# A change to a kernel

A Trainium2 kernel in raw Bass. Each change is traced through the code before it is run; then its result is given, and at the end why.

## The inputs

From the reference program:

~~~python
D_MODEL = 1024
BATCH = 1
SEQ = 1024
DEPTH = 1
DEC_BATCH = 8
DEC_SEQ = 16
PAST_LEN = 1024
CHUNK = 64
GMLP_CHUNK = 128
GMLP_WIDTH = D_MODEL // 2
GMLP_HEADS = 4
GMLP_HEAD_DIM = GMLP_WIDTH // GMLP_HEADS
SSM_WIDTH = D_MODEL - GMLP_WIDTH
SSM_GROUP = 16
SSM_GROUPS = SSM_WIDTH // SSM_GROUP
SSM_STATE = 64
MIX_WIDTH = GMLP_WIDTH + SSM_WIDTH
IN_WIDTH = 2 * GMLP_WIDTH + SSM_WIDTH
N_EXPERTS = 16
N_EXPERT_GROUPS = 4
EXPERTS_PER_GROUP = N_EXPERTS // N_EXPERT_GROUPS
TOP_K = 2
D_EXPERT = D_MODEL // 2
EPS = 1e-6
DT_MIN = 1e-3
DT_MAX = 1e-1
kernel_name = 'hybrid_gmlp_s5_moe_stream_step'
F32 = jnp.float32
~~~

The reference program's inputs, by name, type and shape:

~~~text
x_prompt: float32 [1, 1024, 1024]
x_sample: float32 [8, 16, 1024]
c_prompt: float32 [1, 1024]
c_sample: float32 [8, 1024]
state_s5_re: float32 [1, 8, 32, 64]
state_s5_im: float32 [1, 8, 32, 64]
w_ada: float32 [1, 1024, 6144]
b_ada: float32 [1, 6144]
g_norm_mix: float32 [1, 1024]
g_norm_ffn: float32 [1, 1024]
w_in: float32 [1, 1024, 1536]
gmlp_v_gain: float32 [1, 512]
gmlp_w_spatial: float32 [1, 4, 128, 128]
gmlp_b_spatial: float32 [1, 4, 128]
s5_a_re: float32 [1, 32, 64]
s5_a_im: float32 [1, 32, 64]
s5_log_dt: float32 [1, 32]
s5_b_re: float32 [1, 32, 64, 16]
s5_b_im: float32 [1, 32, 64, 16]
s5_c_re: float32 [1, 32, 16, 64]
s5_c_im: float32 [1, 32, 16, 64]
s5_d: float32 [1, 32, 16]
s5_w_glu: float32 [1, 512, 512]
s5_b_glu: float32 [1, 512]
w_out: float32 [1, 1024, 1024]
w_router: float32 [1024, 16]
b_router: float32 [16]
w_gate: float32 [1, 16, 1024, 512]
w_up: float32 [1, 16, 1024, 512]
w_down: float32 [1, 16, 512, 1024]
g_final: float32 [1024]
~~~

## The kernel

This version passes the check below. Parts that the changes do not touch are left out, as marked.

~~~python
import math
from contextlib import ExitStack
import concourse.bass as bass
from concourse import mybir
ALU = mybir.AluOpType
ACT = mybir.ActivationFunctionType
AX = mybir.AxisListType
F32 = mybir.dt.float32
I32 = mybir.dt.int32
BF16 = mybir.dt.bfloat16
F32R = mybir.dt.float32r
P = 128
D = 1024
KD = D // P
SEQ, DB, DS = 1024, 8, 16
NT = (SEQ + DB * DS) // P
# ... lines 17 to 22 stand in the diff
SG, SQ, SS = 32, 16, 64
PR = SG // 2
L = 8
CH = TOK // L
CP = SEQ // L
SB = 2
NE, NG, EG = 16, 4, 4
DE = D // 2
KE = DE // P
BN = 192
# ... lines 33 to 35 left out
EXTRA = 2 * TOK // (BN + 1)
MAXB = NE + EXTRA
# ... lines 38 to 44 left out
def hybrid_step(nc, x_prompt, x_sample, c_prompt, c_sample, state_re, state_im, w_ada, b_ada, g_mix, g_ffn,
# ... lines 46 to 49 left out
    with ctx:
        def sb(name, shape, dt=F32):
            return ctx.enter_context(nc.sbuf_tensor(name, shape, dt))
# ... lines 53 to 68 left out
        def area(region, start, *shape, parts=P):
            n = math.prod(shape)
            a = off[region] + start
            flat = arena[0:parts, a:a + n]
            if len(shape) == 1:
                return flat
            names = ["i", "j", "k", "l"][:len(shape)]
            return flat.rearrange("p (" + " ".join(names) + ") -> p " + " ".join(names),
                                  **dict(zip(names[1:], shape[1:])))
# ... lines 78 to 85 left out
        ubT = area("RD", 0, 2, L, CH)
        U = area("RE", 0, SG, CH)
        yT = area("RE", 0, KG, L * CH)
        W = area("RF", 0, 2, PR, L + 1, SQ)
# ... lines 90 to 100 stand in the diff
        vgain = area("RD", 1536, GW)
# ... lines 102 to 111 stand in the diff
        gnat = area("RT", 0, 2, SB, L, SQ)
        gt = area("RD", 1536, 2, SB, P)
# ... lines 114 to 137 left out
        wv_raw, wv_lo = rounded("wv_raw", "RW", 8192, KD, 512, dt=F32), rounded("wv_lo", "RW", 8192, KD, 512)
        wv_hi = rounded("wv_hi", "RB", 0, KD, 512)
# ... lines 140 to 154 left out
        ident = sb("ident", [P, P])
        tri = sb("tri", [P, P], BF16)
        ones = sb("ones", [P, P], BF16)
        modT = sb("modT", [P, 48, NC])
# ... lines 159 to 165 stand in the diff
        aT = sb("aT", [P, 2, PR])
        h0 = sb("h0", [P, 2, DB, PR])
        q = sb("q", [P, 24, PR])
        qi = sb("qi", [P, PR], I32)
        bb = sb("bb", [P, 2, PR, SQ])
        dq = sb("dq", [SQ, SG])
# ... lines 172 to 174 left out
        wr = sb("wr", [P, KD, NE])
        brt = sb("brt", [P, NE])
        mv = sb("mv", [P, NT, 2])
        small = area("RC", 2304, 20, NT)
        ohb = sb("ohb", [P, NT, NE], BF16)
        ebase = sb("ebase", [P, NE])
# ... lines 181 to 189 stand in the diff
        tab = sb("tab", [1, 32], I32)
        nblk = sb("nblk", [1, 2], I32)
        idx = sb("idx", [HB, 2], I32)
        eps = sb("eps", [P, 1])
        b64 = area("RC", 2560, 32, parts=1)
        at_place = area("RT", 0, NT * BN).bitcast(BF16).rearrange("p (j n) -> p j n", n=BN)
        in_block = area("RG", D, 2 * NT, MAXB)
        num = area("RG", 2 * D, 2 * NT * MAXB).bitcast(BF16).rearrange("p (r j n) -> p r j n", r=2, n=MAXB)
# ... lines 198 to 211 stand in the diff
                 "dt_in mg_in stats_v std_v mod_all").split()
        S = {n: sem(n) for n in names}
        LDS = [sem(f"ld_slice{n}") for n in range(SLOTS)]
        block = ctx.enter_context(nc.Block())
        def chained(eng, s):
            count = [0]
            def link(ins):
                count[0] += 1
                ins.then_inc(s, 1)
                eng.wait_ge(s, count[0])
# ... lines 222 to 228 left out
        LDW = [S["ld_w0"], S["ld_w1"], S["ld_w2"]]
        assert [place[item] % 3 for item in (("glu", 0), ("out", 0), ("out", 1), ("in", 1))] == [0, 1, 2, 2]
        def arrived(eng, item):
            n = place[item]
            eng.wait_ge(LDW[n % 3], 16 * (n // 3 + 1))
            return ring[:, n % 3]
        def ada_bank(c):
            return B[(4 if c < 4 else 0) + c % 2]
        x_rows = x_prompt[0].rearrange("(t p) d -> t p d", p=P)
        xs_rows = x_sample.rearrange("b s d -> (b s) d")
        def x_tile(t):
# ... lines 240 to 248 stand in the diff
        def _(sp):
            sp.dma_start(rows[0:8, 0], c_prompt.rearrange("a (k p) -> (a k) p", p=P)).then_inc(S["ld_vec"], 16)
            sp.dma_start(rows[8:72, 0], c_sample.rearrange("a (k p) -> (a k) p", p=P)).then_inc(S["ld_vec"], 16)
            for n in range(3):
                kind, c = ORDER[n]
                sp.dma_start(ring[:, n], cols(WSRC[kind], c)).then_inc(LDW[n], 16)
                if n == 0:
                    sp.dma_start(rows[0:48, 1], b_ada.rearrange("a (k p) -> (a k) p", p=P)).then_inc(S["ld_mlp"], 16)
                    sp.dma_start(rows[48:56, 1], g_mix.rearrange("a (k p) -> (a k) p", p=P)).then_inc(S["ld_mlp"], 16)
                    sp.dma_start(rows[56:64, 1], g_ffn.rearrange("a (k p) -> (a k) p", p=P)).then_inc(S["ld_mlp"], 16)
                    sp.dma_start(rows[64:68, 1], b_glu.rearrange("a (k p) -> (a k) p", p=P)).then_inc(S["ld_mlp"], 16)
            for n in range(3, len(ORDER)):
                if n == place["ada", 5]:
                    sp.wait_ge(S["kt_done"], 1)
                    sp.wait_ge(S["zeroed"], 1)
                    for s in range(L):
                        sp.dma_start(MT[SQ * s:SQ * s + SQ, :, SQ * s:P], KT[:, :, 0:P - SQ * s]).then_inc(S["mt_placed"], 16)
# ... lines 266 to 272 left out
                dst = {"glu": ring[:, n % 3, 0:4], "out": wo_raw[c % 2][:, :, :]}.get(kind, ring[:, n % 3])
                if (kind, c) == ("in", 1):
                    dst = wv_raw[:, :, :]
# ... lines 276 to 281 left out
            def slices(e, used):
                for n, (kind, f) in enumerate(SLICE_ORDER):
# ... lines 284 to 287 left out
                    else:
                        w = w_gate if kind == "gate" else w_up
                        src = w[0, e].rearrange("a (k p) n -> p (a k) n", p=P)[:, :, P * f:P * f + P]
# ... lines 291 to 293 left out
            sp.wait_ge(S["list_sb"], 1)
            sp.dma_start(list_d.rearrange("(b n) a -> b (n a)", n=BN), list_i).then_inc(S["list_out"], 16)
            sp.wait_ge(S["tab_done"], 1)
# ... lines 297 to 300 left out
            for t in range(NT):
                sp.wait_ge(S["fin_done"], t + 1)
                dst = y_prompt[0].rearrange("(t p) d -> t p d", p=P)[t] if t < TP else y_sample.rearrange("b s d -> (b s) d")
                sp.dma_start(dst, fin[:, t % 4]).then_inc(S[f"y_done{t % 4}"], 16)
# ... lines 305 to 307 left out
            sp.wait_ge(S["v_out"], 16)
        @block.gpsimd
# ... lines 310 to 315 stand in the diff
            g.memset(eps[:, :], EPS).then_inc(S["consts"], 1)
            g.memset(ones[:, :], 1.0).then_inc(S["consts"], 1)
# ... lines 318 to 340 stand in the diff
                if s == 0:
                    gp.wait_ge(S["xt_ps"], NT)
# ... lines 343 to 361 left out
            gp.wait_ge(S["g_ps"], PR // SB)
            g.memset(wS, 0.0).then_inc(S["ws_zero"], 1)
# ... lines 364 to 369 stand in the diff
            gp.wait_ge(S["list_out"], 16)
            gp.wait_ge(S["h2_out0"], 16 * 5)
            gp.wait_ge(S["h2_out1"], 16 * 4)
            def rows_of_block(first):
                gp.dma_start(idx[:, :], list_d[first].rearrange("(h p) a -> p (h a)", p=HB)).then_inc(S["idx_in"], 16)
            def gather_rows():
                for h in range(2):
                    gp.indirect_dma_start(out=XR[:, h], out_offset=None, in_=h2_d,
                                          in_offset=bass.IndirectOffsetOnAxis(ap=idx[:, h:h + 1], axis=0)).then_inc(S["rows_in"], 16)
            rows_of_block(slice(0, BN))
            gp.wait_ge(S["idx_in"], 16)
            gather_rows()
            gp.wait_ge(S["rows_in"], 32)
            gp.wait_ge(S["tab_done"], 1)
# ... lines 384 to 388 left out
                gp.sem_inc(S["idx_seen"], 1)
# ... lines 390 to 393 left out
            gp.sem_inc(S["idx_seen"], 1)
            gp.wait_ge(S["w_used"], SLOTS * n_blocks)
            gp.sem_inc(S["idx_seen"], 1)
# ... lines 397 to 404 left out
            gp.wait_ge(S["ld_gain"], 48)
# ... lines 406 to 409 left out
                g.tensor_tensor(fin[:, t % 4], fin[:, t % 4], gfin, ALU.mult).then_inc(S["fin_done"], 1)
        @block.scalar
# ... lines 412 to 456 stand in the diff
                act.wait_ge(S["xt_ps"], t + 1)
                if t < TP:
                    for k in range(4, KD):
                        last = a.activation(hT[:, k, P * t:P * t + P], B[2 * (t % 2) + k // 4][:, P * (k % 4):P * (k % 4) + P],
# ... lines 461 to 479 stand in the diff
                if t >= 2:
                    act.wait_ge(S["v_ps"], t - 1)
                a.copy(hm_hi[:, t % 2], hT[:, :, P * t:P * t + P]).then_inc(S["hmh_done"], 1)
            for n in range(12):
# ... lines 484 to 487 left out
                a.copy(ubT[:, j % 2, :, 48 * tb:48 * tb + 48],
                       B[4 + n % 4][:, 0:384].rearrange("p (c s) -> p s c", s=L)).then_inc(S["ub_sb"], 1)
# ... lines 490 to 502 stand in the diff
            for n in range(SG // 8):
                act.wait_ge(S["kt_ps"], n + 1)
# ... lines 505 to 513 left out
            act.dma_start(vgain, v_gain[0].partition_broadcast(P)).then_inc(S["ld_gain"], 16)
            act.dma_start(bsp, b_sp[0].partition_broadcast(P)).then_inc(S["ld_gain"], 16)
# ... lines 516 to 597 left out
            def h2_columns(t):
                act.wait_ge(S["h2t_ps"], t + 1)
                if t >= 2:
                    act.wait_ge(S["lg_ps"], t - 1)
                for h in range(2):
                    last = a.copy(h2T[:, t % 2, 4 * h:4 * h + 4], B[h][:, :].rearrange("p (k m) -> p k m", k=4))
                last.then_inc(S["h2t_sb"], 1)
                act.dma_start(h2_d[P * t:P * t + P], h2r[:, t % 2]).then_inc(S[f"h2_out{t % 2}"], 16)
            for t in range(NT):
                act.wait_ge(S["x1_done"], t + 1)
                lk(a.activation(junk_h, X1[:, t], ACT.Square, accum_out=st[:, 0, t:t + 1]))
                a.activation(st[:, 1, t:t + 1], st[:, 0, t:t + 1], ACT.Sqrt, scale=1.0 / D, bias=eps[:, 0:1]).then_inc(S["ss_done"], 1)
# ... lines 610 to 612 left out
                    m_high(t + 2)
            h2_columns(NT - 1)
# ... lines 615 to 621 stand in the diff
                for h in range(2):
                    last = a.copy(gfb[:, n - 6, 512 * h:512 * h + 512], B[4 + 2 * (n % 2) + h][:, :])
                last.then_inc(S["bc_sb"], 1)
            def high_parts(i, *slots):
                for n in slots:
                    act.wait_ge(LDS[n], 16 * i + 16)
                    a.copy(w_hi[n], w_raw[n]).then_inc(S["hi_done"], 1)
            act.wait_ge(S["h2_out0"], 16 * 5)
            act.wait_ge(S["h2_out1"], 16 * 4)
            high_parts(0, *range(8))
            act.wait_ge(S["tab_done"], 1)
            n_blocks = act.value_load(nblk[0:1, 0:1], min_val=NE, max_val=NE + EXTRA)
            last_block = act.value_load(nblk[0:1, 1:2], min_val=NE - 1, max_val=NE + EXTRA - 1)
            def rows_to_columns(i, h):
                act.wait_ge(S["xt2_ps"], 2 * i + h + 1)
# ... lines 637 to 668 left out
            for t in range(NT):
                act.wait_ge(S["fin_ss"], t + 1)
                lk(a.activation(junk_h, X1[:, t], ACT.Square, accum_out=st[:, 0, t:t + 1]))
                a.activation(st[:, 1, t:t + 1], st[:, 0, t:t + 1], ACT.Sqrt, scale=1.0 / D, bias=eps[:, 0:1]).then_inc(S["fin_rs"], 1)
# ... lines 673 to 677 left out
                a.activation(fin[:, t % 4], X1[:, t], ACT.Copy, scale=st[:, 4, t:t + 1]).then_inc(S["fin_scaled"], 1)
        @block.tensor
        def _(pe):
            T = nc.tensor
            pe.wait_ge(S["consts"], 1)
            pe.wait_ge(S["ld_vec"], 16 * 2)
            T.transpose(B[0][:, 128:200], rows[0:72, 0], ident[0:72, 0:72]).then_inc(S["cols_t"], 1)
            def modulation(c):
                w = arrived(pe, ("ada", c))
# ... lines 687 to 698 stand in the diff
                    last = T.transpose(B[banks + k // 4][:, P * (k % 4):P * (k % 4) + P], x[:, P * k:P * k + P], ident[:, :])
                return last
            def x_turned(t):
                pe.wait_ge(S["x_norm"], t + 1)
                if t >= 2:
# ... lines 704 to 718 stand in the diff
            modulation_turned(1)
            x_turned(1)
            modulation(3)
            modulation_turned(2)
# ... lines 723 to 745 stand in the diff
                    last = T.matmul(B[4 + n % 4][:, 0:384], w[:, k, P * j:P * j + P], hT[:, k, 384 * tb:384 * tb + 384],
                                    start=(k == 0), stop=(k == KD - 1))
# ... lines 748 to 751 left out
            pe.wait_ge(S["w_table"], 1)
# ... lines 753 to 851 left out
            def spread(n, src, first, own, banks=0):
                if n >= 2:
                    pe.wait_ge(S["bc_sb"], min(n - 1, 6))
                if n % 2:
                    pe.wait_ge(S["wide_in"], n // 2 + 1)
                for k in range(KD):
                    col = src[:, first + k]
                    wide = col[:, 0:1].to_broadcast([P, P]) if n % 2 == 0 else own[:, P * k:P * k + P]
                    last = T.transpose(B[banks + 2 * (n % 2) + k // 4][:, P * (k % 4):P * (k % 4) + P], wide, ident[:, :])
                last.then_inc(S["bc_ps"], 1)
# ... lines 862 to 877 left out
            pe.wait_ge(S["bc_sb"], 6)
            pe.wait_ge(S["sig_sb"], 16)
            def h2_turn(t):
                pe.wait_ge(S["h2_rows"], t + 1)
                if t:
                    pe.wait_ge(S["h2t_sb"], t)
# ... lines 884 to 889 stand in the diff
            for t in range(NT):
                for h in range(2):
                    n = 2 * t + h
                    if n >= 4:
                        pe.wait_ge(S["wo_used"], n - 3)
                    pe.wait_ge(S["ml_done"], t + 1)
                    if t == 0:
                        pe.wait_ge(S["wo_lo_done"], 4 + 4 * h)
# ... lines 898 to 903 left out
                    last.then_inc(S["wo_ps"], 1)
# ... lines 905 to 908 left out
            pe.wait_ge(S["wo_ps"], 2 * NT)
# ... lines 910 to 913 left out
            router(NT - 1)
            pe.wait_ge(S["wo_used"], 2 * NT)
# ... lines 916 to 936 stand in the diff
            n_blocks = pe.value_load(nblk[0:1, 0:1], min_val=NE, max_val=NE + EXTRA)
            last_block = pe.value_load(nblk[0:1, 1:2], min_val=NE - 1, max_val=NE + EXTRA - 1)
            def turn_rows(i):
                pe.wait_ge(S["rows_in"], 32 * i + 32)
                for h in range(2):
# ... lines 942 to 944 left out
                    last.then_inc(S["xt2_ps"], 1)
            turn_rows(0)
            pe.wait_ge(S["xt2_ps"], 2)
# ... lines 948 to 951 left out
            def block_on_pe(i, more):
# ... lines 953 to 963 left out
                for f in range(KE):
# ... lines 965 to 980 left out
                    if f == 1 and more:
                        pe.wait_ge(S["xt2_ps"], 2 * i + 4)
# ... lines 983 to 987 left out
        def _(dve):
            v = nc.vector
# ... lines 990 to 997 stand in the diff
                lk(tt(o[0], t[0], t[1], ALU.subtract))
# ... lines 999 to 1001 left out
            def modulation(c):
                dve.wait_ge(S["ada_ps"], c + 1)
                tt(modT[:, 4 * c:4 * c + 4], ada_bank(c)[:, 0:4 * NC].rearrange("p (j c) -> p j c", j=4),
                   vecT[:, 4 * c:4 * c + 4].unsqueeze(2).to_broadcast([P, 4, NC]), ALU.add).then_inc(S["ada_sb"], 1)
            def x_normalised(t):
                dve.wait_ge(S["sq_done"], t + 1)
                lk(v.reciprocal(st[:, 4, t:t + 1], st[:, 1, t:t + 1]))
                v.tensor_scalar(xin[t % 8], xin[t % 8], st[:, 4, t:t + 1], None, ALU.mult).then_inc(S["x_norm"], 1)
            x_normalised(0)
            x_normalised(1)
            dve.wait_ge(S["cond_done"], 2)
# ... lines 1013 to 1019 left out
            for t in range(NT):
                dve.wait_ge(S["xt_ps"], t + 1)
# ... lines 1022 to 1026 left out
                else:
                    for k in range(KD):
                        src = B[2 * (t % 2) + k // 4][:, P * (k % 4):P * (k % 4) + P].rearrange("p (b s) -> p b s", b=DB)
                        o = hT[:, k, P * t:P * t + P].rearrange("p (b s) -> p b s", b=DB)
                        lk(tt(o, src, Am[:, k, 1:NC].unsqueeze(2).to_broadcast([P, DB, DS]), ALU.mult))
                        last = tt(o, o, modT[:, k, 1:NC].unsqueeze(2).to_broadcast([P, DB, DS]), ALU.add)
# ... lines 1033 to 1040 stand in the diff
            lk(v.tensor_copy(qi[:, :], q[:, 10]))
            lk(v.tensor_copy(q[:, 10], qi[:, :]))
# ... lines 1043 to 1048 left out
            wrap(q[:, 3])
            lk(v.tensor_scalar(q[:, 7], q[:, 3], PI / 2, None, ALU.add))
# ... lines 1051 to 1057 stand in the diff
            lk(tt(LP[:, 1, :, 1], q[:, 4], q[:, 8], ALU.mult))
            n = 1
            while n < L:
# ... lines 1061 to 1105 left out
            lk(tt(W[:, 0], wtmp, wtmp2, ALU.subtract))
            lk(tt(wtmp, lam[1], cx[0], ALU.mult))
# ... lines 1108 to 1116 stand in the diff
            for r in range(2):
                dve.wait_ge(S[f"ub_out{r}"], 16 * KG // 2)
# ... lines 1119 to 1125 stand in the diff
            for t in range(NT):
                if t + 2 < NT:
# ... lines 1128 to 1133 left out
            dve.wait_ge(S["ld_gain"], 32)
# ... lines 1135 to 1208 left out
            for t in range(NT):
# ... lines 1210 to 1212 left out
                src = B[t % 2][:, :]
# ... lines 1214 to 1245 left out
            for t in range(NT):
# ... lines 1247 to 1264 left out
                tt(h2r[:, t % 2], h2r[:, t % 2], bc[:, 2 + c], ALU.add).then_inc(S["h2_rows"], 1)
                if t + 2 < NT:
                    m_low(t + 2)
            def low_parts(i, *slots):
                for n in slots:
                    dve.wait_ge(S["hi_done"], SLOTS * i + n + 1)
                    tt(w_lo[n], w_raw[n], w_hi[n], ALU.subtract).then_inc(S["lo_done"], 1)
            dve.wait_ge(S["lg_ps"], NT)
            dve.wait_ge(S["v_out"], 16)
            r3 = [rt[:, n].rearrange("p (t e) -> p t e", e=NE) for n in range(16)]
            r4 = [rt[:, n].rearrange("p (g e) -> p g e", e=EG) for n in range(16)]
            n9 = small[:, 0:8]
            col = lambda n: n9[:, n]
            spread = lambda x: x.unsqueeze(2).to_broadcast([P, NT, NE])
# ... lines 1279 to 1285 stand in the diff
            lk(tt(r3[1], r3[1], spread(col(1)), ALU.mult))
            def rank(o, x, t, w):
# ... lines 1288 to 1302 left out
            gsel = g1f.unsqueeze(2).to_broadcast([P, NT * NG, EG])
            lk(v.tensor_scalar(rt[:, 6], rt[:, 2], 0.5, None, ALU.is_lt))
# ... lines 1305 to 1313 stand in the diff
            for r in range(2, ROUNDS):
                lk(v.tensor_scalar(cum, cnt, r * BN + 0.5, None, ALU.is_gt))
# ... lines 1316 to 1331 left out
            by = lambda x, n: x.unsqueeze(2).to_broadcast([P, 2 * NT, n])
            of = lambda x, n: x.unsqueeze(1).to_broadcast([P, 2 * NT, n])
            lk(tt(in_block, by(pos, MAXB), of(firsts[:, :], MAXB), ALU.is_ge))
            lk(v.tensor_reduce(blk, in_block, AX.X, ALU.add))
# ... lines 1336 to 1347 stand in the diff
            for k in range(2):
                lk(tt(rt[:, 8], rt[:, 6 + k], rt[:, 1], ALU.mult))
                lk(v.tensor_reduce(col(2 + k), r3[8], AX.X, ALU.add))
# ... lines 1351 to 1362 left out
            v.tensor_copy(nblk[:, :], shift[0:1, 0:2]).then_inc(S["tab_done"], 1)
# ... lines 1364 to 1456 left out
~~~

## The check

Each version is built for the chip and then run in the instruction-level simulator with its race detector on. The run must end, and the outputs must be finite and agree with the reference within bounds. A version can fail by a data race, a semaphore race, a deadlock, NaN or inf, wrong values, a read of memory that it has not written, or a refusal by the build. The simulator fills memory that was never written with NaN and refuses most reads of bytes that still belong to an earlier tile.

## Change 1, to the kernel above

~~~diff
--- before.py
+++ after.py
@@ -17,6 +17,7 @@
 TP = SEQ // P
 TOK = NT * P
 NC = 1 + DB
+CG = 32
 GW = D // 2
 GH = 4
 KG = GW // P
@@ -90,11 +91,14 @@
         X1 = area("RE", 0, NT, D)
         MT = area("RG", 0, SG, P)
         xin = [area(r, D * n, D) for r, n in (("RT", 0), ("RT", 1), ("RC", 0), ("RC", 1), ("RE", 0), ("RE", 1), ("RE", 2), ("RE", 3))]
-        rows = area("RB", 0, 2, P)
-        arow = area("RB", 256, 2, P)
-        srow = area("RB", 512, 2, P)
-        crow = area("RB", 768, 4, P)
-        wsrow = area("RB", 1280, GH, P)
+        rows = area("RF", 0, 2, P)
+        arow = area("RF", 256, 2, P)
+        srow = area("RF", 512, 2, P)
+        crow = area("RF", 768, 4, P)
+        wsrow = area("RF", 1280, GH, P)
+        dtrow = area("RF", 2304, 2, SS)
+        dtnat = area("RF", 2432, 2)
+        dqnat = area("RF", 2436, SQ)
         junk_x = area("RB", 2304, 512).bitcast(BF16)
         junk_h = area("RT", 2048, 512).bitcast(BF16)
         zf = area("RD", 2048, 256)
@@ -102,10 +106,10 @@
         bsp = area("RD", 512, GH, P)
         smp = area("RT", 1024, 6, PR, DB)
         cc = area("RT", 2048, 2, PR, SQ)
-        arows = area("RD", 1024, 512, parts=NC)
+        arows = area("RD", 1024, 512)
         EH = area("RT", 512, 2, PR, SS)
         wS = area("RT", 0, GH, P)
-        bnat = area("RB", 1792, 2, PR, SQ)
+        bnat = area("RF", 1792, 2, PR, SQ)
         wtmp = area("RC", 0, 2, PR, L + 1, SQ)[:, 0]
         wtmp2 = area("RC", 2304, PR, L + 1, SQ)
         KT = area("RE", 0, SG, P, parts=SQ)
@@ -159,7 +163,9 @@
         Am = sb("Am", [P, KD, NC])
         Af = sb("Af", [P, KD, NC])
         vecT = sb("vecT", [P, 68])
-        cT = sb("cT", [P, NC, KD])
+        early = sb("early", [P, KD * CG])
+        cT = early[:, :].rearrange("p (k c) -> p k c", k=KD)
+        sel = sb("sel", [P, NC])
         wT = sb("wT", [P, GH, P])
         LP = sb("LP", [P, 2, PR, L + 1])
         LR = sb("LR", [P, 2, PR, L])
@@ -181,9 +187,7 @@
         iot = sb("iot", [1, EXTRA])
         etab = sb("etab", [1, NE])
         lst = sb("lst", [P, 2, NT], I32)
-        blocks = sb("blocks", [P, MAXB])
-        firsts = sb("firsts", [P, MAXB])
-        places = sb("places", [P, BN])
+        places, blocks, firsts = early[:, 0:BN], early[:, BN:BN + MAXB], early[:, BN + MAXB:BN + 2 * MAXB]
         tok_low = sb("tok_low", [P, 1])
         tok_high = sb("tok_high", [P, 2, NT])
         gates = sb("gates", [P, 2, NT])
@@ -198,14 +202,14 @@
         blk = area("RG", 3 * D, 2 * NT)
         list_i = area("RG", 3 * D + 64, BN, parts=MAXB).bitcast(I32)
         B = [ctx.enter_context(nc.psum_tensor(f"bank{i}", [P, 512], F32)) for i in range(8)]
-        names = ("ys_zero idx_seen wide_in ws_zero ld_gain ld_vec ld_s5 ld_c ld_mlp ld_x0 ld_x1 ld_x2 ld_x3 ld_w0 "
+        names = ("dt_wide route_dve route_pe ld_ws ys_zero idx_seen wide_in ws_zero ld_gain ld_vec ld_s5 ld_c ld_mlp ld_x0 ld_x1 ld_x2 ld_x3 ld_w0 "
                  "ld_w1 ld_w2 ld_xres consts zeroed cols_t cond_t s5_t ws_t vec_t cond_done w_table kt_ps kt_sb "
                  "kt_done mt_placed ada_rows ada_ps ada_sb am_done sq_done x_norm xt_ps ht_sb_v ht_sb_s ring_used "
                  "ub_ps ub_sb ub_out0 ub_out1 u_in v_ps v_gelu v_done v_out uu_ps u_sb e_done g_nat g_ps g_sb "
                  "v5_ps v5_used h_done ws_done mix_ps mix_sb y_ps y_sb y_out y_in glu_ps sig_sb b_done bc_ps "
-                 "bc_sb wo_ps wo_used x1_done ss_done h2_rows h2_out0 h2_out1 h2t_ps h2t_sb lg_ps exp_done e_in "
-                 "wv_hi_done wv_lo_done hmh_done hml_done wo_hi_done wo_lo_done mh_done ml_done oh_done pre_ps "
-                 "num_done place_done list_ps list_sb list_out tab_done idx_in rows_in xt2_ps xt2_sb gate_done "
+                 "bc_sb wo_ps wo_used x1_done ss_done h2_rows h2_out0 h2_out1 h2t_ps h2t_sb lg_ps exp_done "
+                 "wv_hi_done wv_lo_done hmh_done hml_done wo_hi_done wo_lo_done mh_done ml_done "
+                 "place_done list_sb list_out tab_done idx_in rows_in xt2_ps xt2_sb gate_done "
                  "up_done he_full silu_done he_done w_used hi_done lo_done xh_done down_ps out_sb out_d rows_free "
                  "comb_in0 comb_in1 comb_in2 comb_in3 comb_used comb_scaled fin_ss fin_rs rs_done fin_scaled "
                  "fin_done y_done0 y_done1 y_done2 y_done3 fs_t fs_sb fs_out chain_v chain_s chain_g wdiag e_out "
@@ -240,9 +244,9 @@
             return x_rows[t] if t < TP else xs_rows
         def c_rows(eng, r, c_in):
             for h in range(2):
-                for gg in range(8):
-                    src = c_in[0, 16 * h + 2 * gg:16 * h + 2 * gg + 2].rearrange("a q p -> q a p")
-                    eng.dma_start(crow[16 * gg:16 * gg + 16, 2 * r + h].rearrange("q (a p) -> q a p", a=2), src).then_inc(S["ld_c"], 16)
+                for a_in in range(2):
+                    src = c_in[0, 16 * h:16 * h + 16].rearrange("(gg a) q p -> a gg q p", a=2)[a_in]
+                    eng.dma_start(crow[:, 2 * r + h, SS * a_in:SS * a_in + SS], src).then_inc(S["ld_c"], 16)
         def y_store(eng, pos):
             eng.dma_start(y_d[:, pos].rearrange("(g q) c -> q g c", q=SQ), Y[SQ * pos:SQ * pos + SQ]).then_inc(S["y_out"], 16)
         @block.sync
@@ -310,6 +314,11 @@
         def _(gp):
             g = nc.gpsimd
             lk = chained(gp, S["chain_g"])
+            lk(g.memset(cT[:, :, :], 0.0))
+            lk(g.memset(sel[:, :], 0.0))
+            for j in range(P // CG):
+                lk(g.affine_select(out=sel[:, :], in_=sel[:, :], compare_op=ALU.not_equal, fill=1.0, base=-CG * j,
+                                   pattern=[[-1, NC]], channel_multiplier=1))
             lk(g.memset(ident[:, :], 0.0))
             lk(g.affine_select(out=ident[:, :], in_=ident[:, :], compare_op=ALU.not_equal, fill=1.0, base=0,
                                pattern=[[-1, P]], channel_multiplier=1))
@@ -318,23 +327,22 @@
             lk(g.memset(tri[:, :], 1.0))
             g.affine_select(out=tri[:, :], in_=tri[:, :], compare_op=ALU.is_gt, fill=0.0, base=0,
                             pattern=[[1, P]], channel_multiplier=-1).then_inc(S["consts"], 1)
-            gp.dma_start(arow[0:PR, 0], a_re[0].rearrange("(g a) p -> g (a p)", a=2)).then_inc(S["ld_s5"], 16)
-            gp.dma_start(arow[0:PR, 1], a_im[0].rearrange("(g a) p -> g (a p)", a=2)).then_inc(S["ld_s5"], 16)
-            for r, (s_in, b_in) in enumerate(((state_re, b_re), (state_im, b_im))):
-                gp.dma_start(srow[:, r], s_in[0].rearrange("b (g a) p -> (b g) (a p)", a=2)).then_inc(S["ld_s5"], 16)
-                gp.dma_start(bnat[:, r], b_in[0].rearrange("(g a) p q -> (a p) g q", a=2)).then_inc(S["ld_s5"], 16)
-            for a in range(2):
-                gp.dma_start(q[SS * a:SS * a + SS, 0], log_dt[0].rearrange("(g a) -> a g", a=2)[a].partition_broadcast(SS)).then_inc(S["ld_s5"], 16)
-            gp.dma_start(dq[:, :], d_skip[0].rearrange("g q -> q g")).then_inc(S["ld_s5"], 16)
-            c_rows(gp, 0, c_re)
-            c_rows(gp, 1, c_im)
             g.memset(MT, 0.0).then_inc(S["zeroed"], 1)
             g.iota(ebase[:, :], pattern=[[BN, NE]], base=0, channel_multiplier=0, allow_small_or_imprecise_dtypes=True).then_inc(S["zeroed"], 1)
             g.iota(iot[:, :], pattern=[[1, EXTRA]], base=0, channel_multiplier=0, allow_small_or_imprecise_dtypes=True).then_inc(S["zeroed"], 1)
             g.iota(etab[:, :], pattern=[[1, NE]], base=0, channel_multiplier=0, allow_small_or_imprecise_dtypes=True).then_inc(S["zeroed"], 1)
-            for dst, pattern, base, each in ((blocks[:, :], [[1, MAXB]], 0, 0), (firsts[:, :], [[BN, MAXB]], BN, 0), (places[:, :], [[1, BN]], 0, 0),
-                                             (tok_low[:, :], [[0, 1]], 0, 1), (tok_high[:, :, :], [[0, 2], [P, NT]], 0, 0)):
+            for dst, pattern, base, each in ((tok_low[:, :], [[0, 1]], 0, 1), (tok_high[:, :, :], [[0, 2], [P, NT]], 0, 0)):
                 g.iota(dst, pattern=pattern, base=base, channel_multiplier=each, allow_small_or_imprecise_dtypes=True).then_inc(S["zeroed"], 1)
+            gp.wait_ge(LDW[2], 16)
+            gp.dma_start(arow[0:PR, 0], a_re[0].rearrange("(g a) p -> g (a p)", a=2)).then_inc(S["ld_s5"], 16)
+            gp.dma_start(arow[0:PR, 1], a_im[0].rearrange("(g a) p -> g (a p)", a=2)).then_inc(S["ld_s5"], 16)
+            gp.dma_start(dtnat[0:PR], log_dt[0].rearrange("(g a) -> g a", a=2)).then_inc(S["ld_s5"], 16)
+            gp.dma_start(dqnat[0:SG], d_skip[0]).then_inc(S["ld_s5"], 16)
+            for r, (s_in, b_in) in enumerate(((state_re, b_re), (state_im, b_im))):
+                gp.dma_start(srow[:, r], s_in[0].rearrange("b (g a) p -> (b g) (a p)", a=2)).then_inc(S["ld_s5"], 16)
+                gp.dma_start(bnat[:, r], b_in[0].rearrange("(g a) p q -> (a p) g q", a=2)).then_inc(S["ld_s5"], 16)
+            c_rows(gp, 0, c_re)
+            c_rows(gp, 1, c_im)
             gp.wait_ge(S["w_table"], 1)
             for s in range(PR // SB):
                 sl = slice(SB * s, SB * s + SB)
@@ -364,6 +372,8 @@
             gp.wait_ge(S["mix_ps"], NT)
             gp.wait_ge(S["h_done"], 1)
             gp.wait_ge(S["ld_xres"], 32)
+            for dst, pattern, base in ((blocks, [[1, MAXB]], 0), (firsts, [[BN, MAXB]], BN), (places, [[1, BN]], 0)):
+                g.iota(dst, pattern=pattern, base=base, channel_multiplier=0, allow_small_or_imprecise_dtypes=True).then_inc(S["zeroed"], 1)
             lk(g.memset(zf, 0.0))
             gp.dma_start(ys_d[NE * BN:MAXB * BN].rearrange("(p a) (b n) -> p (a b) n", p=64, n=256),
                          zf[0:64].unsqueeze(1).to_broadcast([64, EXTRA * BN // 64 * 4, 256])).then_inc(S["ys_zero"], 16)
@@ -412,45 +422,31 @@
         def _(act):
             a = nc.scalar
             lk = chained(act, S["chain_s"])
-            act.dma_start(wsrow, w_sp[0].rearrange("h i j -> i h j")).then_inc(S["ld_mlp"], 16)
-            act.dma_start(wr[:, :, :], w_router.rearrange("(k p) n -> p k n", p=P)).then_inc(S["ld_mlp"], 16)
-            act.dma_start(brt[:, :], b_router.partition_broadcast(P)).then_inc(S["ld_mlp"], 16)
+            for t in range(4):
+                act.dma_start(xin[t], x_tile(t)).then_inc(S[f"ld_x{t}"], 16)
+            act.dma_start(wsrow, w_sp[0].rearrange("h i j -> i h j")).then_inc(S["ld_ws"], 16)
             def x_sumsq(t):
                 act.wait_ge(S[f"ld_x{t % 4}"], 16 * (t // 4 + 1))
                 lk(a.activation(junk_x, xin[t % 8], ACT.Square, accum_out=st[:, 0, t:t + 1]))
                 a.activation(st[:, 1, t:t + 1], st[:, 0, t:t + 1], ACT.Sqrt, scale=1.0 / D, bias=eps[:, 0:1]).then_inc(S["sq_done"], 1)
-            def x_load(t):
-                if t >= 8:
-                    act.wait_ge(S["xt_ps"], t - 7)
-                act.dma_start(xin[t % 8], x_tile(t)).then_inc(S[f"ld_x{t % 4}"], 16)
             def modulation_rows(c):
                 act.wait_ge(S["ring_used"], place["ada", c] + 1)
                 if c:
                     act.wait_ge(S["ada_ps"], c)
-                a.copy(arows, ada_bank(c)[0:NC, :]).then_inc(S["ada_rows"], 1)
+                a.copy(arows, ada_bank(c)[:, :]).then_inc(S["ada_rows"], 1)
             act.wait_ge(S["cols_t"], 1)
-            a.activation(cT[:, :, :], B[0][:, 128:200].rearrange("p (j k) -> p j k", k=KD), ACT.Silu).then_inc(S["cond_done"], 1)
-            for t in range(4):
-                act.dma_start(xin[t], x_tile(t)).then_inc(S[f"ld_x{t}"], 16)
-            act.wait_ge(S["ws_t"], 1)
-            a.copy(wT[:, :, :], B[3][:, :].rearrange("p (h i) -> p h i", h=GH)).then_inc(S["ws_done"], 1)
-            act.wait_ge(S["consts"], 3)
-            x_sumsq(0)
-            x_load(4)
-            x_sumsq(1)
-            x_load(5)
-            modulation_rows(0)
+            a.activation(cT[:, :, 0:NC].rearrange("p k j -> p j k"), B[0][:, 128:200].rearrange("p (j k) -> p j k", k=KD), ACT.Silu).then_inc(S["cond_done"], 1)
             act.wait_ge(S["vec_t"], 1)
             a.copy(vecT[:, :], B[6][:, 0:68]).then_inc(S["cond_done"], 1)
-            x_sumsq(2)
-            x_load(6)
-            modulation_rows(1)
-            x_sumsq(3)
-            x_load(7)
+            act.wait_ge(S["consts"], 3)
+            for t in range(4):
+                x_sumsq(t)
+                act.dma_start(xin[t + 4], x_tile(t + 4)).then_inc(S[f"ld_x{t}"], 16)
+                if t in (1, 2):
+                    modulation_rows(t - 1)
             x_sumsq(4)
             modulation_rows(2)
             x_sumsq(5)
-            x_load(8)
             modulation_rows(3)
             act.wait_ge(S["am_done"], 1)
             for t in range(NT):
@@ -461,19 +457,9 @@
                                             ACT.Identity, scale=Am[:, k, 0:1], bias=modT[:, k, 0:1])
                     last.then_inc(S["ht_sb_s"], 1)
                 if t + 6 < NT:
+                    if t + 6 == 8:
+                        act.dma_start(xin[0], x_tile(8)).then_inc(S["ld_x0"], 16)
                     x_sumsq(t + 6)
-            act.wait_ge(S["s5_t"], 1)
-            a.copy(aT[:, :, :], B[6][:, 0:32].rearrange("p (r g) -> p r g", r=2)).then_inc(S["cond_t"], 1)
-            a.copy(h0[:, :, :, :], B[6][:, 128:384].rearrange("p (r b g) -> p r b g", r=2, b=DB)).then_inc(S["cond_t"], 1)
-            a.copy(cc, B[7][:, :].rearrange("p (r g q) -> p r g q", r=2, g=PR)).then_inc(S["cond_t"], 1)
-            act.wait_ge(S["ld_s5"], 16 * 9)
-            a.activation(q[:, 1], q[:, 0], ACT.Exp).then_inc(S["dt_in"], 1)
-            act.wait_ge(S["mg_in"], 1)
-            a.activation(q[:, 4], q[:, 2], ACT.Exp).then_inc(S["dt_in"], 1)
-            a.activation(q[:, 5], q[:, 2], ACT.Exp, scale=float(L)).then_inc(S["dt_in"], 1)
-            act.wait_ge(S["mg_in"], 2)
-            a.activation(q[:, 8], q[:, 6], ACT.Sin).then_inc(S["dt_in"], 1)
-            a.activation(q[:, 9], q[:, 7], ACT.Sin).then_inc(S["dt_in"], 1)
             def v_weights_high(k):
                 a.copy(wv_hi[:, k], wv_raw[:, k]).then_inc(S["wv_hi_done"], 1)
             def v_columns_high(t):
@@ -490,13 +476,30 @@
                 if tb == 2:
                     act.wait_ge(S["ub_sb"], n + 1)
                     act.dma_start(ub_d[P * j:P * j + P], ubT[:, j % 2]).then_inc(S[f"ub_out{j % 2}"], 16)
+                if n < 4:
+                    if n == 0:
+                        arrived(act, ("in", 1))
+                    v_weights_high(2 * n)
+                    v_weights_high(2 * n + 1)
+                if n == 4:
+                    act.wait_ge(S["s5_t"], 1)
+                    a.copy(q[:, 0], B[0][:, 32:48]).then_inc(S["dt_in"], 1)
+                    a.copy(aT[:, :, :], B[0][:, 0:32].rearrange("p (r g) -> p r g", r=2)).then_inc(S["cond_t"], 1)
+                    a.copy(h0[:, :, :, :], B[0][:, 128:384].rearrange("p (r b g) -> p r b g", r=2, b=DB)).then_inc(S["cond_t"], 1)
+                    a.copy(cc, B[1][:, :].rearrange("p (r g q) -> p r g q", r=2, g=PR)).then_inc(S["cond_t"], 1)
+                    a.copy(dq[:, :], B[0][0:SQ, 48:48 + SG]).then_inc(S["cond_t"], 1)
+                    a.copy(wT[:, :, :], B[2][:, :].rearrange("p (h i) -> p h i", h=GH)).then_inc(S["ws_done"], 1)
+                    act.wait_ge(S["dt_in"], 1)
+                    a.activation(q[:, 1], q[:, 0], ACT.Exp).then_inc(S["dt_in"], 1)
+                    act.wait_ge(S["mg_in"], 1)
+                    a.activation(q[:, 4], q[:, 2], ACT.Exp).then_inc(S["dt_in"], 1)
+                    a.activation(q[:, 5], q[:, 2], ACT.Exp, scale=float(L)).then_inc(S["dt_in"], 1)
                 if n == 6:
-                    act.wait_ge(S["w_table"], 1)
-                    arrived(act, ("in", 1))
-                if n >= 6:
-                    v_weights_high(n - 6)
-            v_weights_high(6)
-            v_weights_high(7)
+                    act.wait_ge(S["mg_in"], 2)
+                    a.activation(q[:, 8], q[:, 6], ACT.Sin).then_inc(S["dt_in"], 1)
+                    a.activation(q[:, 9], q[:, 7], ACT.Sin).then_inc(S["dt_in"], 1)
+                    act.dma_start(wr[:, :, :], w_router.rearrange("(k p) n -> p k n", p=P)).then_inc(S["ld_ws"], 16)
+                    act.dma_start(brt[:, :], b_router.partition_broadcast(P)).then_inc(S["ld_ws"], 16)
             act.wait_ge(S["ht_sb_v"], NT)
             v_columns_high(0)
             v_columns_high(1)
@@ -615,7 +618,7 @@
             act.wait_ge(S["wo_ps"], 2 * NT)
             widen(gfb[:, 1], modT, 40)
             act.dma_start(gfin, g_final.partition_broadcast(P)).then_inc(S["ld_gain"], 16)
-            act.wait_ge(S["e_in"], 1)
+            act.wait_ge(S["route_dve"], 1)
             a.activation(rt[:, 1], rt[:, 0], ACT.Exp).then_inc(S["exp_done"], 1)
             for n in range(6, 8):
                 act.wait_ge(S["bc_ps"], n + 1)
@@ -687,12 +690,13 @@
                 if c >= 2:
                     pe.wait_ge(S["ada_sb"], c - 1)
                 for k in range(KD):
-                    last = T.matmul(ada_bank(c)[0:NC, :], cT[:, :, k], w[:, k], start=(k == 0), stop=(k == KD - 1))
+                    j = k % (P // CG)
+                    last = T.matmul(ada_bank(c)[CG * j:CG * j + CG, :], cT[:, k], w[:, k], start=(k == j), stop=(k != j))
                 last.then_inc(S["ring_used"], 1)
             def modulation_turned(c):
                 pe.wait_ge(S["ada_rows"], c + 1)
                 for j in range(4):
-                    last = T.transpose(ada_bank(c)[:, NC * j:NC * j + NC], arows[:, P * j:P * j + P], ident[0:NC, 0:NC])
+                    last = T.matmul(ada_bank(c)[:, NC * j:NC * j + NC], arows[:, P * j:P * j + P], sel[:, :], start=True, stop=True)
                 last.then_inc(S["ada_ps"], 1)
             def turned(x, t, banks):
                 for k in range(KD):
@@ -704,15 +708,11 @@
                     pe.wait_ge(S["ht_sb_v"], t - 1)
                     pe.wait_ge(S["ht_sb_s"], t - 1)
                 turned(xin[t % 8], t, 2 * (t % 2)).then_inc(S["xt_ps"], 1)
+            pe.wait_ge(S["ld_mlp"], 16 * 4)
+            T.transpose(B[6][:, 0:68], rows[0:68, 1], ident[0:68, 0:68]).then_inc(S["vec_t"], 1)
             pe.wait_ge(S["cond_done"], 1)
             modulation(0)
-            pe.wait_ge(S["ld_mlp"], 16 * 7)
-            for h in range(GH):
-                last = T.transpose(B[3][:, P * h:P * h + P], wsrow[:, h], ident[:, :])
-            last.then_inc(S["ws_t"], 1)
-            T.transpose(B[6][:, 0:68], rows[0:68, 1], ident[0:68, 0:68]).then_inc(S["vec_t"], 1)
             modulation(1)
-            pe.wait_ge(S["ws_done"], 1)
             modulation_turned(0)
             x_turned(0)
             modulation(2)
@@ -723,23 +723,31 @@
             modulation_turned(3)
             for t in range(2, NT):
                 x_turned(t)
-            pe.wait_ge(S["ld_s5"], 16 * 9)
-            pe.wait_ge(S["ld_c"], 16 * 32)
+            pe.wait_ge(S["ada_sb"], 4)
             pe.wait_ge(S["cond_done"], 2)
-            for r in range(2):
-                T.transpose(B[6][:, PR * r:PR * r + PR], arow[0:PR, r], ident[0:PR, 0:PR])
-                T.transpose(B[6][:, P + P * r:2 * P + P * r], srow[:, r], ident[:, :])
-            for n in range(4):
-                last = T.transpose(B[7][:, P * n:P * n + P], crow[:, n], ident[:, :])
-            last.then_inc(S["s5_t"], 1)
-            pe.wait_ge(S["ada_sb"], 4)
-            pe.wait_ge(S["cond_t"], 3)
+            def s5_turned():
+                pe.wait_ge(S["ld_s5"], 16 * 8)
+                pe.wait_ge(S["ld_c"], 16 * 8)
+                pe.wait_ge(S["ld_ws"], 16)
+                pe.wait_ge(S["dt_wide"], 1)
+                for r in range(2):
+                    T.transpose(B[0][:, PR * r:PR * r + PR], arow[0:PR, r], ident[0:PR, 0:PR])
+                    T.transpose(B[0][:, P + P * r:2 * P + P * r], srow[:, r], ident[:, :])
+                T.transpose(B[0][:, 32:48], dtrow[0:PR].rearrange("p a s -> p (a s)"), ident[0:PR, 0:PR])
+                T.transpose(B[0][0:SQ, 48:48 + SG], dqnat[0:SG], ident[0:SG, 0:SG])
+                for n in range(4):
+                    T.transpose(B[1][:, P * n:P * n + P], crow[:, n], ident[:, :])
+                for h in range(GH):
+                    last = T.transpose(B[2][:, P * h:P * h + P], wsrow[:, h], ident[:, :])
+                last.then_inc(S["s5_t"], 1)
             w = arrived(pe, ("in", 2))
             for n in range(12):
                 j, tb = divmod(n, 3)
                 if n < 3:
                     pe.wait_ge(S["ht_sb_v"], 3 * (n + 1))
                     pe.wait_ge(S["ht_sb_s"], min(TP, 3 * (n + 1)))
+                if n == 4:
+                    s5_turned()
                 if n >= 4:
                     pe.wait_ge(S["ub_sb"], n - 3)
                 for k in range(KD):
@@ -884,6 +892,8 @@
                 turned(h2r[:, t % 2], t, 0).then_inc(S["h2t_ps"], 1)
             def router(t):
                 pe.wait_ge(S["h2t_sb"], t + 1)
+                if t == 0:
+                    pe.wait_ge(S["ld_ws"], 16 * 3)
                 for k in range(KD):
                     last = T.matmul(B[2][:, NE * t:NE * t + NE], h2T[:, t % 2, k], wr[:, k], start=(k == 0), stop=(k == KD - 1))
                 last.then_inc(S["lg_ps"], 1)
@@ -916,21 +926,21 @@
             for n in (6, 7):
                 spread(n, modT, 40, gfb[:, 1], banks=4)
             pe.wait_ge(S["consts"], 3)
-            pe.wait_ge(S["oh_done"], 1)
+            pe.wait_ge(S["route_dve"], 2)
             oh = ohb[:, :, :].rearrange("p t e -> p (t e)")
             T.matmul(B[3][:, 0:NT * NE], tri[:, :], oh, start=True, stop=False)
             for d in range(1, NT):
                 T.matmul(B[3][:, NE * d:NT * NE], ones[:, :], oh[:, 0:(NT - d) * NE], start=False, stop=(d == NT - 1))
             for t in range(NT):
                 last = T.matmul(B[2][:, 256:256 + NE], ones[:, :], oh[:, NE * t:NE * t + NE], start=(t == 0), stop=(t == NT - 1))
-            last.then_inc(S["pre_ps"], 1)
-            pe.wait_ge(S["num_done"], 1)
+            last.then_inc(S["route_pe"], 1)
+            pe.wait_ge(S["route_dve"], 3)
             for c in range(2 * NT):
                 if c % 3 == 0:
                     pe.wait_ge(S["place_done"], c // 3 + 1)
                 for r in range(2):
                     last = T.matmul(B[0][0:MAXB, 0:BN], num[:, r, c], at_place[:, c], start=(c == 0 and r == 0), stop=(c == 2 * NT - 1 and r == 1))
-            last.then_inc(S["list_ps"], 1)
+            last.then_inc(S["route_pe"], 1)
             pe.wait_ge(S["list_sb"], 1)
             pe.wait_ge(S["bc_sb"], 8)
             pe.wait_ge(S["tab_done"], 1)
@@ -990,8 +1000,6 @@
             lk = chained(dve, S["chain_v"])
             def tt(o, a, b, op):
                 return v.tensor_tensor(o, a, b, op)
-            dve.wait_ge(S["ws_done"], 1)
-            v.memset(wT[64:P, :, 0:64], 0.0).then_inc(S["ws_done"], 1)
             def cmul(o, x, y, t):
                 lk(tt(t[0], x[0], y[0], ALU.mult))
                 lk(tt(t[1], x[1], y[1], ALU.mult))
@@ -1033,8 +1041,15 @@
                 last.then_inc(S["ht_sb_v"], 1)
                 if t + 6 < NT:
                     x_normalised(t + 6)
-            dve.wait_ge(S["cond_t"], 3)
-            dve.wait_ge(S["dt_in"], 1)
+            dve.wait_ge(S["ld_s5"], 16 * 8)
+            v.tensor_copy(dtrow[0:PR], dtnat[0:PR].unsqueeze(2).to_broadcast([PR, 2, SS])).then_inc(S["dt_wide"], 1)
+            for k in range(KD):
+                dve.wait_ge(S["wv_hi_done"], k + 1)
+                tt(wv_lo[:, k], wv_raw[:, k], wv_hi[:, k], ALU.subtract).then_inc(S["wv_lo_done"], 1)
+            dve.wait_ge(S["ws_done"], 1)
+            v.memset(wT[64:P, :, 0:64], 0.0).then_inc(S["ws_done"], 1)
+            dve.wait_ge(S["cond_t"], 4)
+            dve.wait_ge(S["dt_in"], 2)
             tt(q[:, 2], aT[:, 0], q[:, 1], ALU.mult).then_inc(S["mg_in"], 1)
             lk(tt(q[:, 3], aT[:, 1], q[:, 1], ALU.mult))
             lk(v.tensor_scalar(q[:, 10], q[:, 3], 1.0 / (2 * PI), None, ALU.mult))
@@ -1051,7 +1066,7 @@
             wrap(q[:, 7])
             lk(v.tensor_scalar(q[:, 7], q[:, 7], 3.1415925, -3.1415925, ALU.min, ALU.max))
             v.tensor_scalar(q[:, 6], q[:, 3], 3.1415925, -3.1415925, ALU.min, ALU.max).then_inc(S["mg_in"], 1)
-            dve.wait_ge(S["dt_in"], 5)
+            dve.wait_ge(S["dt_in"], 6)
             lk(v.memset(LP[:, 0, :, 0], 1.0))
             lk(v.memset(LP[:, 1, :, 0], 0.0))
             lk(tt(LP[:, 0, :, 1], q[:, 4], q[:, 9], ALU.mult))
@@ -1108,9 +1123,6 @@
             lk(tt(wtmp2, lam[0], cx[1], ALU.mult))
             v.scalar_tensor_tensor(out=W[:, 1], in0=wtmp, scalar=-1.0, in1=wtmp2, op0=ALU.mult,
                                    op1=ALU.subtract).then_inc(S["w_table"], 1)
-            for k in range(KD):
-                dve.wait_ge(S["wv_hi_done"], k + 1)
-                tt(wv_lo[:, k], wv_raw[:, k], wv_hi[:, k], ALU.subtract).then_inc(S["wv_lo_done"], 1)
             def v_columns_low(t):
                 dve.wait_ge(S["hmh_done"], t + 1)
                 tt(hm_lo[:, t % 2], hT[:, :, P * t:P * t + P], hm_hi[:, t % 2], ALU.subtract).then_inc(S["hml_done"], 1)
@@ -1119,7 +1131,6 @@
             v_columns_low(0)
             v_columns_low(1)
             dve.wait_ge(S["kt_sb"], 4)
-            dve.wait_ge(S["ld_s5"], 16 * 9)
             dd = dtmp[0:SQ]
             lk(tt(dd, ident[0:SQ, 0:SQ].unsqueeze(1).to_broadcast([SQ, SG, SQ]), dq[:, :].unsqueeze(2).to_broadcast([SQ, SG, SQ]), ALU.mult))
             tt(KT[:, :, 0:SQ], KT[:, :, 0:SQ], dd, ALU.add).then_inc(S["kt_done"], 1)
@@ -1279,7 +1290,7 @@
             lk(tt(r3[0], B[2][:, 0:NT * NE].rearrange("p (t e) -> p t e", e=NE),
                   brt[:, :].unsqueeze(1).to_broadcast([P, NT, NE]), ALU.add))
             lk(v.tensor_reduce(col(0), r3[0], AX.X, ALU.max))
-            tt(r3[0], r3[0], spread(col(0)), ALU.subtract).then_inc(S["e_in"], 1)
+            tt(r3[0], r3[0], spread(col(0)), ALU.subtract).then_inc(S["route_dve"], 1)
             dve.wait_ge(S["exp_done"], 1)
             lk(v.tensor_reduce(col(1), r3[1], AX.X, ALU.add))
             lk(v.reciprocal(col(1), col(1)))
@@ -1305,9 +1316,9 @@
             lk(tt(rt[:, 7], rt[:, 4], rt[:, 6], ALU.subtract))
             for n in (6, 7):
                 lk(tt(r4[n], r4[n], gsel, ALU.mult))
-            tt(ohb[:, :, :], r3[6], r3[7], ALU.add).then_inc(S["oh_done"], 1)
+            tt(ohb[:, :, :], r3[6], r3[7], ALU.add).then_inc(S["route_dve"], 1)
             dve.wait_ge(S["zeroed"], 9)
-            dve.wait_ge(S["pre_ps"], 1)
+            dve.wait_ge(S["route_pe"], 1)
             cnt = B[2][:, 256:256 + NE]
             nb, cum, shift = rt[:, 10, 0:NE], rt[:, 11, 0:NE], rt[:, 12, 0:NE]
             lk(v.tensor_scalar(nb, cnt, BN + 0.5, None, ALU.is_gt))
@@ -1336,12 +1347,12 @@
             lk(v.scalar_tensor_tensor(out=pos, in0=blk, scalar=-float(BN), in1=pos, op0=ALU.mult, op1=ALU.add))
             lk(tt(in_block, of(blocks[:, :], MAXB), by(blk, MAXB), ALU.is_equal))
             lk(v.tensor_scalar(num[:, 0], in_block, tok_low[:, 0:1], None, ALU.mult))
-            tt(num[:, 1], in_block, by(tok_high[:, :, :].rearrange("p k t -> p (k t)"), MAXB), ALU.mult).then_inc(S["num_done"], 1)
+            tt(num[:, 1], in_block, by(tok_high[:, :, :].rearrange("p k t -> p (k t)"), MAXB), ALU.mult).then_inc(S["route_dve"], 1)
             for c in range(0, 2 * NT, 3):
                 tt(at_place[:, c:c + 3], places[:, :].unsqueeze(1).to_broadcast([P, 3, BN]),
                    pos[:, c:c + 3].unsqueeze(2).to_broadcast([P, 3, BN]), ALU.is_equal).then_inc(S["place_done"], 1)
             low_parts(0, 0, 1)
-            dve.wait_ge(S["list_ps"], 1)
+            dve.wait_ge(S["route_pe"], 2)
             v.tensor_copy(list_i, B[0][0:MAXB, 0:BN]).then_inc(S["list_sb"], 1)
             lk(v.scalar_tensor_tensor(out=pos, in0=blk, scalar=float(BN), in1=pos, op0=ALU.mult, op1=ALU.add))
             lk(v.tensor_copy(lst[:, :, :].rearrange("p k t -> p (k t)"), pos))
~~~

### Trace

1. Hunks in order.
- CG=32.
- rows, arow, srow, crow, wsrow and bnat move from RB to RF; dtrow, dtnat and dqnat are new there. arows grows to 128 partitions.
- `early` [P,256] holds cT, later places, blocks and firsts; `sel` is new.
- The semaphores route_dve, route_pe, ld_ws and dt_wide are new.
- c_rows issues fewer DMAs.
- GpSimd builds cT and sel, waits on LDW[2], then loads. Three iotas move later.
- ScalarE reorders x loads and defers the S5 copies to n == 4 and 6; v_weights_high moves to n < 4.
- TensorE packs modulation in column groups, turns by `sel`, and gains s5_turned in banks 0 to 2.
- VectorE builds dtrow, and wv_lo moves up.
- Routing waits are renamed.

2. RF layout in floats: rows 0-256, arow to 512, srow to 768, crow to 1280, wsrow to 1792, bnat 1792+2·16·16 = 2304, dtrow to 2432, dtnat to 2434, dqnat 2436-2452. No overlap among them. W covers 0 to 4608, so it overlays all of these.

3. Can W be written while a row buffer is still read? VectorE waits `cond_t` 4, which ScalarE raises only after `s5_t`, which follows every transpose of arow, srow, dtrow, dqnat, crow and wsrow. The rows transposes precede them in TensorE order, and matmuls complete in program order. bnat is read in left-out VectorE lines (1061 to 1105); the order of that read against the first W write is not printed. The printed W[:,0] and W[:,1] writes come at the very end of the table.

4. Is cT free of NaN and races? GpSimd clears cT under lk before ident is built. TensorE waits `consts` 1, raised after that chain, then does the transpose that raises cols_t; ScalarE then writes cT[:, :, 0:9]. Columns 9 to 31 stay 0. The silu view is p j k on both sides: [P,9,8].

5. Packed modulation: k=0 gives j=0 and start; k=3 gives j=3 and start; k=4 gives j=0, no start, stop; k=7 gives j=3, stop. Each group writes partitions 32j to 32j+31, exactly one quadrant. The Trainium skill's PSUM page makes the zero region bank × quadrants written, so four open groups in one bank do not clear each other. All are full-height K=128 matmuls, so these are column tiles, not different row tiles. The bank is fully written, 128 partitions, before `a.copy(arows, ada_bank(c)[:, :])`. ring_used sits on the last matmul, which ends last.

6. sel: the value is p - 32j - c; where it is 0, the fill is 1. Four chained selects give sel[32j+c, c] = 1. The turn is arows[:,128 cols].T @ sel = [128,9], summing the four partial sums. The output is 36 columns of the bank after `ada_rows` c+1. The shapes agree. ScalarE rewrites arows only after `ada_ps` c.

7. x loads: ld_x0 gets tiles 0, 4, 8 giving 16, 32, 48; x_sumsq(8) waits 48. xin[4..7] are first uses. Tile 8 goes into xin[0] at t=2, after ScalarE waited `xt_ps` 3, so TensorE has read tile 0. sumsq(6) and (7) at t=0 and 1 find their loads issued. In the preamble, TensorE needs ld_mlp 64 (four sp DMAs, all at n == 0), then cond_done 1, modulation 0 and 1; ScalarE's modulation_rows(0) needs ring_used 1. There is no cycle.

8. ld_s5: a_re, a_im, dtnat, dqnat, and 2·2 more = 8, matching 16·8. ld_c: 2·2·2 = 8, matching. ld_ws: wsrow 16; wr and brt are issued at n == 6, after ScalarE waited s5_t at n == 4, so `ld_ws` 16 can only be wsrow. The router waits 48; brt on VectorE follows lg_ps. Whether another ld_mlp wait expects 112 lies in left-out lines.

9. c_rows: the source [8,16,64] for a_in holds c[16h+2gg+a, q, p]; the destination is crow[:, 2r+h, 64a:64a+64], [128,64]. In flat order, partition 16gg+q receives p. The values are those of the old loop. Does the differing rank matter? Both have 8192 elements; gg stride 2048 and q stride 64 cannot be merged on the DRAM side. The SBUF side takes partitions from dim 0 alone, with step one row. The Trainium skill does not say whether the builder balances unequal shapes; this remains a residual risk.

10. GpSimd's `gp.wait_ge(LDW[2], 16)`: can slot 2's second load fill it? The n=5 load has to wait for the ring tile of n=2 to be used, after TensorE's own wait. The refill wait itself is left out, but the ring's reuse needs it.

11. s5_turned at n == 4 writes banks 0, 1, 2. The last x tiles used banks 2-3 (t=7) and 0-1 (t=8). At n=2 TensorE waited ht_sb_v 9 and ht_sb_s 8, so both readers are done. The ub matmuls use banks 4 to 7, with ada_sb 4 and cond_done 2 waited, so nothing collides with ScalarE's reads. The columns within bank 0 are 0-32, 32-48, 48-80 and 128-384, disjoint. The dt transpose: dtrow[g, a, s] gives partition 64a+s, column g, as the old broadcast did. dq: [32,16] to [16,32].

12. Deadlock around n == 4: TensorE waits dt_wide; VectorE raises it after the nine tiles and ld_s5, before its wv_lo loop. The wv_lo loop needs wv_hi_done 8, which ScalarE reaches at n=3 (2n, 2n+1), needing only ub_ps 4. ScalarE then waits s5_t; q[:,0] makes dt_in 1, exp 2. VectorE waits 2 and raises mg_in 1; exps make 3 and 4; at n=6 mg_in 2, Sins 5 and 6; VectorE waits 6. ws_done is 1 from ScalarE, then 2 from VectorE. Nothing is circular. `arrived(act, ("in", 1))` at n=0 would hang if that load needed ring_used from "in" 2. The assertion puts it in slot 2, and position 5 needs only ring_used 3; ORDER itself is left out.

13. wv_hi in RB is now written before w_table. Everything bnat-like has left RB; junk_x there is ScalarE's own, under lk. wv_lo shares wv_raw's bytes and waits per k on the high part, read before it is replaced.

14. early reuse: 192+27+27 = 246 ≤ 256. The iotas follow mix_ps NT; modulation's last read of cT is earlier only if its left-out TensorE call precedes the mixing. zeroed: 1+3+2 = 6, then +3 = 9; VectorE waits 9 before firsts, blocks and places. GpSimd's waits ahead of these iotas depend on nothing after that VectorE point.

15. Routing: route_dve runs 1 (shifted logits), 2 (one-hot), 3 (num); route_pe 1, 2. Each has one incrementing engine and rising waits, matching the old pairs.

16. No printed line gives a failure. Residual risks are the unequal DMA shapes in c_rows, the left-out bnat reads and the last cT read. The riskiest new access is the row storage in RF under W, closed for all but bnat by `dve.wait_ge(S["cond_t"], 4)`. The forecast is a pass.

Verdict before the run: it passes the check (chance of passing: 70 in 100).

### Result

The version passed the check. It also gave the right result on a Trainium2 chip.

## Why change 1 passed

A near version failed with a semaphore race:

~~~text
SemaphoreRace: Activation (I-653) waits for semaphore $113 ld_x0 >= 16, which can be met by Activation (I-638) (incremented it to 16) and also by Activation (I-642) (incremented it to 32): on hardware the wait may pass after either.
~~~

From that version to this one:

~~~diff
--- before.py
+++ after.py
@@ -423,6 +423,6 @@
             a = nc.scalar
             lk = chained(act, S["chain_s"])
-            for t in range(8):
-                act.dma_start(xin[t], x_tile(t)).then_inc(S[f"ld_x{t % 4}"], 16)
+            for t in range(4):
+                act.dma_start(xin[t], x_tile(t)).then_inc(S[f"ld_x{t}"], 16)
             act.dma_start(wsrow, w_sp[0].rearrange("h i j -> i h j")).then_inc(S["ld_ws"], 16)
             def x_sumsq(t):
@@ -440,10 +440,9 @@
             a.copy(vecT[:, :], B[6][:, 0:68]).then_inc(S["cond_done"], 1)
             act.wait_ge(S["consts"], 3)
-            x_sumsq(0)
-            x_sumsq(1)
-            modulation_rows(0)
-            x_sumsq(2)
-            modulation_rows(1)
-            x_sumsq(3)
+            for t in range(4):
+                x_sumsq(t)
+                act.dma_start(xin[t + 4], x_tile(t + 4)).then_inc(S[f"ld_x{t}"], 16)
+                if t in (1, 2):
+                    modulation_rows(t - 1)
             x_sumsq(4)
             modulation_rows(2)
~~~

The rule comes from the message: a wait must not be satisfiable by an increment that it does not count. `xin` loads four tiles apart share a semaphore, so tiles 0, 4 and 8 take `ld_x0` to 16, 32 and 48.

In the near version, `for t in range(8)` issued tiles 0 and 4 on `ld_x0` with no wait between them. The message reports this: the `ld_x0 >= 16` wait could be met by I-638 (to 16) or I-642 (to 32). The DMA page gives the chip's reason: two DMAs in flight may share partial counts, so 16 need not mean that tile 0 has landed.

Here the first loop issues only tiles 0 to 3. Then `x_sumsq(t)` waits for 16 on `ld_x{t}`, and only afterwards does ScalarE issue `xin[t + 4]` on that semaphore. Tile 8 is issued after `x_sumsq(4)` has waited for 32, and its reuse of `xin[0]` follows `act.wait_ge(S["xt_ps"], t + 1)` at t = 2. The kernel before the change had the same protection, with `x_load(4)` after `x_sumsq(0)`.

The column-group modulation also holds: four open groups in one bank write different quadrants, and the PSUM page says that the bits are cleared per bank and quadrant.

The trace in hindsight. The forecast was right. Step 7 came nearest: it counts 16, 32, 48 and checks the slot reuse of `xin[0]`, but never says that each second load follows the wait for the first, which is what the near version lost. Steps 3 and 5 close the storage and accumulation risks from printed lines, except `bnat`.

Step 12's "position 5" is a guess, since ORDER is left out. Steps 3 (`bnat` reads), 8 (other `ld_mlp` waits), 10 (refill wait) and 14 (last `cT` read) rested on left-out lines. The pass settles step 9's doubt about unequal DMA shapes: the build accepts them and the values are right, in the simulator and on the chip. It shows no race reported for `bnat` and `cT`, though their ordering lines stay unseen.

To carry over. When DMA loads are moved earlier and several share one semaphore, check for each wait below their total that every load it does not count is ordered after that wait, or after the completion of the loads it counts; a correct final total is not enough for such a wait.
